# A change to a kernel

A Trainium2 kernel in Tile for eight cores. Each change is traced through the code before it is run; then its result is given, and at the end why.

## The inputs

From the reference program:

~~~python
D_MODEL = 1024
BATCH = 1
SEQ = 512
DEPTH = 2
N_MIXERS = 2
N_SSD = (DEPTH + 1) // 2
N_GMLP = DEPTH // 2
SSD_EXPAND = 2
SSD_INNER = SSD_EXPAND * D_MODEL
SSD_HEADDIM = 64
SSD_HEADS = SSD_INNER // SSD_HEADDIM
SSD_GROUPS = 8
SSD_STATE = 128
SSD_CONV_DIM = SSD_INNER + 2 * SSD_GROUPS * SSD_STATE
SSD_IN_DIM = 2 * SSD_INNER + 2 * SSD_GROUPS * SSD_STATE + SSD_HEADS
CONV_K = 4
CHUNK = 128
DT_MIN = 0.001
DT_MAX = 0.1
GMLP_INNER = 2 * D_MODEL
GMLP_GROUPS = 16
GMLP_GROUP_DIM = GMLP_INNER // GMLP_GROUPS
GMLP_CHUNK = 128
FFN_DIM = int(math.ceil((8 * D_MODEL / 3) / 256) * 256)
PLE_DIM = 256
RMS_EPS = 1e-6
LN_EPS = 1e-5
kernel_name = 'hybrid_ssd_gmlp_trunk'
_first_inputs = setup_float32
_narrow_inputs = setup_float32
~~~

The reference program's inputs, by name, type and shape, before any split over the cores:

~~~text
x: bfloat16 [1, 512, 1024]
p: bfloat16 [2, 1, 512, 256]
norm_mix: bfloat16 [2, 1024]
norm_ffn: bfloat16 [2, 1024]
ssd_w_in: bfloat16 [1, 1024, 6176]
ssd_conv_w: bfloat16 [1, 4, 4096]
ssd_conv_b: bfloat16 [1, 4096]
ssd_dt_bias: bfloat16 [1, 32]
ssd_a_log: bfloat16 [1, 32]
ssd_d: bfloat16 [1, 32]
ssd_norm_w: bfloat16 [1, 2048]
ssd_w_out: bfloat16 [1, 2048, 1024]
gmlp_w_in: bfloat16 [1, 1024, 4096]
gmlp_b_in: bfloat16 [1, 4096]
gmlp_ln_w: bfloat16 [1, 2048]
gmlp_ln_b: bfloat16 [1, 2048]
gmlp_w_s: bfloat16 [1, 16, 128, 128]
gmlp_b_s: bfloat16 [1, 16, 128]
gmlp_w_out: bfloat16 [1, 2048, 1024]
ffn_w_gate: bfloat16 [2, 1024, 2816]
ffn_w_up: bfloat16 [2, 1024, 2816]
ffn_w_down: bfloat16 [2, 2816, 1024]
ple_w_proj: bfloat16 [2, 256, 1024]
ple_norm: bfloat16 [2, 1024]
ple_gate_norm: bfloat16 [2, 1024]
ple_w_gate: bfloat16 [2, 1024, 1024]
final_norm: bfloat16 [1024]
~~~

## The kernel

This version passes the check below. Parts that the changes do not touch are left out, as marked.

~~~python
from concourse import mybir
import concourse.bass as bass
BF = mybir.dt.bfloat16
HF = mybir.dt.float16
F32 = mybir.dt.float32
ALU = mybir.AluOpType
ACT = mybir.ActivationFunctionType
# ... lines 8 to 14 stand in the diff
        "ssd_a_log": (None, W8),
        "ssd_d": (None, W8),
        "ssd_norm_w": (None, W8),
        "ssd_w_out": (None, W8, None),
        "gmlp_ln_w": (None, W8),
        "gmlp_ln_b": (None, W8),
        "gmlp_w_s": (None, W8, None, None),
        "gmlp_b_s": (None, W8, None),
        "gmlp_w_out": (None, W8, None),
        "ffn_w_gate": (None, None, W8),
        "ffn_w_up": (None, None, W8),
        "ffn_w_down": (None, W8, None),
    }
def kernel(tc, ins, outs):
# ... lines 29 to 35 stand in the diff
            earlier.ins.name,
            mybir.DependencyInfo(mybir.DependencyClass.Sync, mybir.DependencyReason.DATA),
            reason="issue order",
# ... lines 39 to 55 stand in the diff
            return pools[-1].tile(shape, dt, name=name)
        def et(shape, dt=BF, name=None):
            return ep.tile(shape, dt, name=name)
        def pt(shape, dt=F32, tag="a", name="pa"):
            return ps.tile(shape, dt, tag=tag, name=name, bufs={"a": 4, "t": 2, "s": 2}[tag])
        xr = et([128, 4, 1024], name="xr")
# ... lines 62 to 64 left out
        S.dma_start(out=vr0[:], in_=r2(ins["norm_mix"][0:1, :]))
        nc.sync.dma_start(out=xr[:, 0:2, :], in_=xin[:, 0:2, :])
        onesf = ct([128, 128], name="onesf")
# ... lines 68 to 70 left out
        ident = ct([128, 128], name="ident")
        P.affine_select(out=ident[:], in_=onesf[:], pattern=[[-1, 128]], compare_op=ALU.is_equal, fill=0.0, base=0, channel_multiplier=1)
        w_in = ins["ssd_w_in"][0]
        pid = nc.sync.partition_id()
# ... lines 75 to 87 left out
        P.dma_start(out=hv[:, 0, :], in_=ins["ssd_dt_bias"][0:1, :].to_broadcast((128, 4)))
        P.dma_start(out=hv[:, 1, :], in_=ins["ssd_a_log"][0:1, :].to_broadcast((128, 4)))
        vr1 = ct([22, 128], name="vr1")
# ... lines 91 to 93 left out
        P.dma_start(out=vr1[8:12, :], in_=cw[:, bass.ds(gpid * 128 + 2048, 128)])
        P.dma_start(out=vr1[12:16, :], in_=cw[:, bass.ds(gpid * 128 + 3072, 128)])
        P.dma_start(out=vr1[16:18, :], in_=r2(ins["ssd_conv_b"][:, bass.ds(gpid * 256, 256)]))
        P.dma_start(out=vr1[18:19, :], in_=ins["ssd_conv_b"][:, bass.ds(gpid * 128 + 2048, 128)])
        P.dma_start(out=vr1[19:20, :], in_=ins["ssd_conv_b"][:, bass.ds(gpid * 128 + 3072, 128)])
        P.dma_start(out=vr1[20:22, :], in_=r2(ins["ssd_norm_w"]))
        P.dma_start(out=hv[:, 2, :], in_=ins["ssd_d"][0:1, :].to_broadcast((128, 4)))
        tri = ct([128, 128], name="tri")
        P.affine_select(out=tri[:], in_=onesf[:], pattern=[[1, 128]], compare_op=ALU.is_ge, fill=0.0, base=0, channel_multiplier=-1)
        stri = ct([128, 128], name="stri")
        P.affine_select(out=stri[:], in_=onesf[:], pattern=[[-1, 128]], compare_op=ALU.is_gt, fill=0.0, base=0, channel_multiplier=1)
        mhalf = ct([128, 64], F32, name="mhalf")
        V.memset(mhalf[:], -0.5)
        def rsqrt(dst, src):
            p, n = src.shape
            P.tensor_tensor(dst, src, mhalf[0:p, 0:n], ALU.pow)
        xo = et([64, 1024], name="xo")
        po = et([64, 2, 256], name="po")
        vr2 = ct([68, 128], name="vr2")
        def late_rows():
            for j in range(4):
                P.dma_start(out=xo[16 * j : 16 * j + 16, :], in_=ins["x"][0][bass.ds(gpid * 16 + 128 * j, 16), :])
            P.dma_start(out=vr2[0:8, :], in_=r2(ins["norm_mix"][1:2, :]))
            P.dma_start(out=vr2[8:24, :], in_=r2(ins["norm_ffn"]))
            P.dma_start(out=vr2[24:40, :], in_=r2(ins["ple_norm"]))
            P.dma_start(out=vr2[40:56, :], in_=r2(ins["ple_gate_norm"]))
            P.dma_start(out=vr2[56:64, :], in_=ins["final_norm"][:].rearrange("(k c) -> k c", c=128))
            P.dma_start(out=vr2[64:66, :], in_=r2(ins["gmlp_b_in"][:, bass.ds(gpid * 256, 256)]))
            P.dma_start(out=vr2[66:68, :], in_=r2(ins["gmlp_ln_w"]))
            for j in range(4):
                P.dma_start(out=po[16 * j : 16 * j + 16, :, :], in_=ins["p"][:, 0, bass.ds(gpid * 16 + 128 * j, 16), :].rearrange("l t d -> t l d"))
        wo = et([128, 2, 1024], name="wo")
        nc.sync.dma_start(out=wo[:], in_=ins["ssd_w_out"][0].rearrange("(m p) c -> p m c", p=128))
        wg, wu, wd, wpg, wpp = [], [], [], [], []
        def load_ffn(l):
            g = ct([128, 8, 352], name=f"wg{l}")
            d1 = nc.sync.dma_start(out=g[:], in_=ins["ffn_w_gate"][l].rearrange("(k p) c -> p k c", p=128))
            u = ct([128, 8, 352], name=f"wu{l}")
            nc.sync.dma_start(out=u[:], in_=ins["ffn_w_up"][l].rearrange("(k p) c -> p k c", p=128))
            d = ct([128, 3, 1024], name=f"wd{l}")
            nc.sync.dma_start(out=d[:, 0:2, :], in_=ins["ffn_w_down"][l][0:256, :].rearrange("(k p) c -> p k c", p=128))
            nc.sync.dma_start(out=d[0:96, 2, :], in_=ins["ffn_w_down"][l][256:352, :])
            wg.append(g), wu.append(u), wd.append(d)
        def load_ple(l):
            pp = ct([128, 2, 1024], name=f"wpp{l}")
            nc.sync.dma_start(out=pp[:], in_=ins["ple_w_proj"][l].rearrange("(k p) c -> p k c", p=128))
            pg = ct([128, 8, 1024], name=f"wpg{l}")
# ... lines 141 to 152 stand in the diff
        nc.sync.dma_start(out=bvv[:], in_=ins["gmlp_b_in"][:, bass.ds(pid * 256 + 2048, 256)])
        bsr = ct([1, 2, 128], name="bsr")
# ... lines 155 to 177 stand in the diff
                sem = sems.pop(0)
                inc = cc.remote_dma_broadcast_einops(dst, src, remote_sem=sem, **kw)
                cc.wait_inc(sem, inc, acquire=[dst])
            pwm = pt([128, 256], F32, "s", "pss")
            for i in range(14):
                T.matmul(pwm[:], onesf[:], warm[:], start=True, stop=True)
# ... lines 184 to 187 left out
            vec1 = ct([128, 22], F32, name="vec1")
            vec = ct([128, 68], F32, name="vec")
            nmix = [nm0[:], vec[:, 0:8]]
            nffn = [vec[:, 8:16], vec[:, 16:24]]
            nple = [vec[:, 24:32], vec[:, 32:40]]
            nplg = [vec[:, 40:48], vec[:, 48:56]]
            nfin = vec[:, 56:64]
            def vecs(dst, src):
                n = dst.shape[1]
                pv = pt([128, n], BF, "t", "pt")
                T.transpose(pv[:], src[:], ident[0:n, 0:n])
                V.tensor_copy(dst[:], pv[:])
            identf = ct([128, 128], F32, name="identf")
# ... lines 201 to 203 left out
            hnT = et([128, 8, 512], HF, name="hnT")
            pre = et([128, 4, 515], HF, name="pre")
            V.memset(pre[:, :, 0:3], 0.0)
            rsb = et([128, 512], F32, name="rsb")
            ssx = ct([128, 4], F32, name="ssx")
            rsx = ct([128, 4], F32, name="rsx")
            def x_half(q):
                for j in (2 * q, 2 * q + 1):
                    sqx = wk.tile([128, 1024], BF, name="sqx")
                    if j % 2 == 0:
# ... lines 214 to 219 stand in the diff
                pb = pt([128, 256], F32, "s", "pss")
# ... lines 221 to 246 stand in the diff
                        ident[:].rearrange("p (h c) -> p h c", c=64),
                        hv[:, 2, 2 * m : 2 * m + 2].unsqueeze(2).to_broadcast((128, 2, 64)),
                        ALU.mult,
                    )
            dt = ct([128, 4, 4], F32, name="dt")
            dab = ct([128, 4, 4], name="dab")
            sm = ct([128, 4, 12], F32, name="sm")
            Lm = et([128, 4, 512], name="Lm")
            bc4 = lambda a: a.unsqueeze(1).to_broadcast((128, 2, 4))
            def decay(q):
                sl = slice(2 * q, 2 * q + 2)
                pd = pt([128, 2, 4], F32, "s", "pss")
                for jj in range(2):
# ... lines 260 to 265 stand in the diff
                V.tensor_tensor(v[:], v[:], bc4(hv[:, 0, :]), ALU.add)
                V.scalar_tensor_tensor(na[:], v[:], -1.0, v[:], ALU.mult, ALU.min)
                S.activation(na[:], na[:], ACT.Exp)
# ... lines 269 to 280 stand in the diff
                    V.tensor_tensor(
                        rh[:],
                        tri[:].unsqueeze(1).to_broadcast((128, 4, 128)),
# ... lines 284 to 292 stand in the diff
            h = ct([128, 8, 64], F32, name="h")
            pT = ct([128, 4, 64], name="pT")
            def own_rows():
                px = pt([128, 8, 64], BF, "t", "pt")
                for o in range(8):
                    T.transpose(px[:, o, :], xo[:, 128 * o : 128 * o + 128], ident[0:64, 0:64])
                V.tensor_copy(h[:], px[:])
                px = pt([128, 4, 64], BF, "t", "pt")
                for l in range(2):
                    for k in range(2):
                        T.transpose(px[:, 2 * l + k, :], po[:, l, 128 * k : 128 * k + 128], ident[0:64, 0:64])
                V.tensor_copy(pT[:], px[:])
            xbc = et([128, 4, 512], HF, name="xbc")
# ... lines 306 to 319 stand in the diff
                    pp = pt([128, N])
# ... lines 321 to 332 stand in the diff
                cs = slice(128 * j, 128 * j + 128)
                B, C = xbc[:, 2, cs], xbc[:, 3, cs]
                ptk = pt([128, 384], HF, "t", "pt")
                for c in range(3):
                    T.transpose(ptk[:, 128 * c : 128 * c + 128], xbc[:, c, cs], identh[:])
                pcb = pt([128, 128], F32, "s", "pss")
                T.matmul(pcb[:], B, C, start=True, stop=True)
                cbm = wk.tile([128, 128], BF, name="cbm")
                V.tensor_tensor(cbm[:], pcb[:], tri[:], ALU.mult)
                wm = wk.tile([128, 4, 128], BF, name="wm")
                V.tensor_tensor(wm[:], Lm[:, j, :].rearrange("p (h l) -> p h l", l=128), cbm[:].unsqueeze(1).to_broadcast((128, 4, 128)), ALU.mult)
                xd = wk.tile([128, 256], BF, name="xd")
                V.tensor_tensor(h4(xd[:]), h4(ptk[:, 0:256]), hb(dt[:, j, :]), ALU.mult)
                xe = wk.tile([128, 256], BF, name="xe")
# ... lines 347 to 352 stand in the diff
                    for hh in (2 * m, 2 * m + 1):
                        T.matmul(py[:, 64 * hh : 64 * hh + 64], wm[:, hh, :], xd[:, 64 * hh : 64 * hh + 64], start=False, stop=True, skip_group_check=True)
                if j > 0:
                    pyo = pt([128, 256])
                    T.matmul(pyo[:], C, st[:, j, :], start=True, stop=True)
                if j < 3:
                    pst = pt([128, 256])
                    T.matmul(pst[:], bt[:], xe[:], start=True, stop=True)
                    if j == 0:
                        V.tensor_copy(st[:, 1, :], pst[:])
                    else:
# ... lines 364 to 369 stand in the diff
                    V.tensor_tensor(h4(y1[:]), h4(pyo[:]), hb(sm[:, j, 0:4]), ALU.mult)
                    V.tensor_tensor(y1[:], y1[:], py[:], ALU.add)
                    V.tensor_tensor(g[:], y1[:], sz[:, j, :], ALU.mult)
                else:
                    V.tensor_tensor(g[:], py[:], sz[:, j, :], ALU.mult)
                gs = wk.tile([128, 256], BF, name="gs")
                ss = wk.tile([128, 1], F32, name="gss")
                S.activation(gs[:], g[:], ACT.Square, accum_out=ss[:])
                V.tensor_scalar(ss[:], ss[:], 1.0 / 256, 1e-5, ALU.mult, ALU.add)
# ... lines 379 to 417 stand in the diff
                    T.matmul(pn[:], sq[:, o, :], onesf[:, 0:1], start=o == 0, stop=o == 7)
                rs = wk.tile([nt, 1], F32, name="nrs")
# ... lines 420 to 461 stand in the diff
                for o in range(8):
                    for k in range(2):
# ... lines 464 to 504 stand in the diff
                rws = wk.tile([1, 2, 2, 128], BF, name="rws")
                rwf = wk.tile([1, 2, 128], F32, name="rwf")
# ... lines 507 to 512 stand in the diff
                    T.matmul(pc[:, g, :], lnbr[:, gs], rws[:, 0, g, :], start=True, stop=False)
# ... lines 514 to 586 stand in the diff
                    pf = pt([16, 512])
                    for o in range(4):
                        T.matmul(pf[:, 128 * o : 128 * o + 128], hw[:, 4 * i + o, :], identf[:], start=True, stop=True)
                    if i:
# ... lines 591 to 653 stand in the diff
~~~

## The check

Each version is built for the chip and then run in the instruction-level simulator with its race detector on. The run must end, and the outputs must be finite and agree with the reference within bounds. A version can fail by a data race, a semaphore race, a deadlock, NaN or inf, wrong values, a read of memory that it has not written, or a refusal by the build. The simulator fills memory that was never written with NaN and refuses most reads of bytes that still belong to an earlier tile. Tile gives a tile its slot at its first write; tiles of one tag take their slots in the order in which the code first writes them, while other ready work may be reordered; a deadlock over slots is found when the kernel is built.

## Change 1, to the kernel above

~~~diff
--- before.py
+++ after.py
@@ -8,7 +8,36 @@
 AX = mybir.AxisListType
 G = [list(range(8))]
 W8 = ("core_a", "core_b", "hbm")
-PARTS = [(0, 1), (1, 1), (2, 1), (3, 1)]
+NP = 4
+BUFS = {"esq": 1, "ew": 1, "rws": 1, "rwf": 1, "a2s": 3, "hns": 4, "nsq": 4, "nhw": 3, "nrs": 4, "hg": 3, "pth": 3, "pbase": 3, "sg": 3}
+SSD_TILES = ("sqx", "rh", "dtv", "dtn", "cbm", "wm", "xd", "xe", "bt", "sd", "g", "y1", "gs", "gss", "gn")
+class Steps:
+    def __init__(self):
+        self.now, self.live, self.done = 0.0, [], {}
+    def add(self, gen, prio):
+        self.live.append([gen, prio, self.now, None])
+    def fire(self, name, lat=0.0):
+        self.done[name] = self.now + lat
+    def run(self):
+        while self.live:
+            for th in self.live:
+                if th[3] is not None and th[3] in self.done:
+                    th[2], th[3] = max(th[2], self.done[th[3]]), None
+            free = [th for th in self.live if th[3] is None]
+            self.now = max(self.now, min(th[2] for th in free))
+            th = min((th for th in free if th[2] <= self.now), key=lambda th: (th[1], th[2]))
+            try:
+                r = next(th[0])
+            except StopIteration:
+                self.live.remove(th)
+                continue
+            if isinstance(r, str):
+                th[3] = r
+                continue
+            self.now += r[0]
+            th[2] = self.now + r[1]
+            if len(r) > 2:
+                th[1] = r[2]
 def input_shard_spec():
     return {
         "ssd_dt_bias": (None, W8),
@@ -29,7 +58,6 @@
     nc = tc.nc
     V, S, P, T = nc.vector, nc.scalar, nc.gpsimd, nc.tensor
     out = outs[0]
-    NP = len(PARTS)
     def dep(later, earlier):
         tc.add_manual_dep(
             later.ins,
@@ -39,17 +67,17 @@
         )
     with (
         tc.sbuf_pool(name="const", bufs=1) as cp,
-        tc.sbuf_pool(name="common", bufs=2) as common,
+        tc.sbuf_pool(name="common", bufs=3) as common,
         tc.psum_pool(name="ps", bufs=1) as ps,
     ):
         pools = [cp]
+        late_cm = []
         tmp_cm = tc.sbuf_pool(name="tmp0", bufs=2)
-        tmps = [tmp_cm.__enter__()]
+        tmp0 = tmp_cm.__enter__()
         class wk:
             @staticmethod
             def tile(shape, dt, name):
-                pool = common if name in ("a2s", "nsq", "nhw", "nrs", "hns") else tmps[-1]
-                return pool.tile(shape, dt, name=name)
+                return (tmp0 if name in SSD_TILES else common).tile(shape, dt, name=name, bufs=BUFS.get(name, 2))
         early_cm = tc.sbuf_pool(name="early", bufs=1)
         ep = early_cm.__enter__()
         def ct(shape, dt=BF, name=None):
@@ -141,12 +169,17 @@
             for q in range(2):
                 nc.sync.dma_start(out=pg[:, 4 * q : 4 * q + 4, :], in_=ins["ple_w_gate"][l].rearrange("(k p) c -> p k c", p=128)[:, 4 * q : 4 * q + 4, :])
             wpp.append(pp), wpg.append(pg)
+        def load_gmlp():
+            wgi = ct([128, 8, 512], name="wgi")
+            gin = ins["gmlp_w_in"][0]
+            nc.sync.dma_start(out=wgi[:, :, 256:512], in_=gin[:, bass.ds(pid * 256 + 2048, 256)].rearrange("(k p) c -> p k c", p=128))
+            nc.sync.dma_start(out=wgi[:, :, 0:256], in_=gin[:, bass.ds(pid * 256, 256)].rearrange("(k p) c -> p k c", p=128))
+            wgo = ct([128, 2, 1024], name="wgo")
+            nc.sync.dma_start(out=wgo[:], in_=ins["gmlp_w_out"][0].rearrange("(m p) c -> p m c", p=128))
+            return wgi, wgo
+        gw = []
         load_ffn(0)
         load_ple(0)
-        wgi = ct([128, 8, 512], name="wgi")
-        gin = ins["gmlp_w_in"][0]
-        nc.sync.dma_start(out=wgi[:, :, 256:512], in_=gin[:, bass.ds(pid * 256 + 2048, 256)].rearrange("(k p) c -> p k c", p=128))
-        nc.sync.dma_start(out=wgi[:, :, 0:256], in_=gin[:, bass.ds(pid * 256, 256)].rearrange("(k p) c -> p k c", p=128))
         wsn = ct([128, 2, 128], name="wsn")
         nc.sync.dma_start(out=wsn[:], in_=ins["gmlp_w_s"][0].rearrange("g t s -> t g s"))
         bvv = ct([1, 256], name="bvv")
@@ -155,23 +188,19 @@
         nc.sync.dma_start(out=bsr[:], in_=ins["gmlp_b_s"][:])
         lnbr = ct([1, 256], name="lnbr")
         nc.sync.dma_start(out=lnbr[:], in_=ins["gmlp_ln_b"][:])
-        wgo = ct([128, 2, 1024], name="wgo")
-        nc.sync.dma_start(out=wgo[:], in_=ins["gmlp_w_out"][0].rearrange("(m p) c -> p m c", p=128))
         a2a_d, ag_d, st_d, fin_d = {}, {}, {}, {}
         shared = []
-        fin = ct([64, 8, 1024], name="fin")
-        for q, (j0, nj) in enumerate(PARTS):
-            nt = 16 * nj
+        for q in range(NP):
             for s in range(4):
                 if s < 2:
-                    a2a_d[s, q] = ct([128, 8, 8 * nt], HF if s == 0 else BF, name=f"a2a{s}_{q}")
-                    ag_d[s, q] = ct([128, 8, 8, nt], HF, name=f"ag{s}_{q}")
+                    a2a_d[s, q] = ct([128, 8, 128], HF if s == 0 else BF, name=f"a2a{s}_{q}")
+                    ag_d[s, q] = ct([128, 8, 8, 16], HF, name=f"ag{s}_{q}")
                     shared += [a2a_d[s, q][:], ag_d[s, q][:]]
                 else:
                     a2a_d[s, q], ag_d[s, q] = a2a_d[1, q], ag_d[s - 2, q]
-            st_d[q] = ct([128, 8, nj, 6], F32, name=f"st{q}")
-            fin_d[q] = fin[16 * q : 16 * q + 16]
-            shared += [st_d[q][:], fin_d[q]]
+            st_d[q] = ct([128, 8, 6], F32, name=f"st{q}")
+            fin_d[q] = ag_d[0, q][:].rearrange("p r o t -> p (r o t)").bitcast(BF)
+            shared.append(st_d[q][:])
         with tc.collective(replica_groups=G, shared_outs=shared, sems=9 * NP) as cc:
             sems = list(cc.sems)
             def send(dst, src, **kw):
@@ -214,6 +243,21 @@
                         S.activation(sqx[:], xr[:, j, :], ACT.Square, accum_out=ssx[:, j : j + 1])
                     else:
                         V.scalar_tensor_tensor(sqx[:], xr[:, j, :], 1.0, xr[:, j, :], ALU.mult, ALU.mult, accum_out=ssx[:, j : j + 1])
+                for k2 in range(4):
+                    px = pt([128, 2, 256], BF, "t", "pt")
+                    for kk in range(2):
+                        k = 2 * k2 + kk
+                        for jj in range(2):
+                            T.transpose(px[:, kk, 128 * jj : 128 * jj + 128], xr[:, 2 * q + jj, 128 * k : 128 * k + 128], ident[:])
+                    yield 0.26, 0
+                    for kk in range(2):
+                        k = 2 * k2 + kk
+                        dst = hnT[:, k, 256 * q : 256 * q + 256]
+                        if kk == 0:
+                            V.tensor_scalar(dst, px[:, kk, :], nmix[0][:, k : k + 1], None, ALU.mult)
+                        else:
+                            S.activation(dst, px[:, kk, :], ACT.Copy, scale=nmix[0][:, k : k + 1])
+            def x_rs(q):
                 sl = slice(2 * q, 2 * q + 2)
                 V.tensor_scalar(rsx[:, sl], ssx[:, sl], 1.0 / 1024, 1e-6, ALU.mult, ALU.add)
                 rsqrt(rsx[:, sl], rsx[:, sl])
@@ -221,26 +265,17 @@
                 for jj in range(2):
                     T.matmul(pb[:, 128 * jj : 128 * jj + 128], rsx[:, 2 * q + jj : 2 * q + jj + 1].to_broadcast((128, 128)), identf[:], start=True, stop=True)
                 S.copy(rsb[:, 256 * q : 256 * q + 256], pb[:])
-                for k2 in range(4):
-                    px = pt([128, 2, 256], BF, "t", "pt")
-                    for kk in range(2):
-                        k = 2 * k2 + kk
-                        for jj in range(2):
-                            T.transpose(px[:, kk, 128 * jj : 128 * jj + 128], xr[:, 2 * q + jj, 128 * k : 128 * k + 128], ident[:])
-                    for kk in range(2):
-                        k = 2 * k2 + kk
-                        dst = hnT[:, k, 256 * q : 256 * q + 256]
-                        if kk == 0:
-                            V.tensor_scalar(dst, px[:, kk, :], nmix[0][:, k : k + 1], None, ALU.mult)
-                        else:
-                            S.activation(dst, px[:, kk, :], ACT.Copy, scale=nmix[0][:, k : k + 1])
             dg = et([128, 4, 4, 128], HF, name="dg")
             dD = et([128, 2, 128], HF, name="dD")
             aneg = ct([128, 4], F32, name="aneg")
             def conv_setup():
                 for c in range(4):
-                    for t in range(4):
-                        P.tensor_scalar(dg[:, c, t, :], ident[:], vec1[:, 4 * c + t : 4 * c + t + 1], None, ALU.mult)
+                    (P if c % 2 else V).tensor_tensor(
+                        dg[:, c, :, :],
+                        ident[:].unsqueeze(1).to_broadcast((128, 4, 128)),
+                        vec1[:, 4 * c : 4 * c + 4].unsqueeze(2).to_broadcast((128, 4, 128)),
+                        ALU.mult,
+                    )
                 for m in range(2):
                     P.tensor_tensor(
                         dD[:, m, :].rearrange("p (h c) -> p h c", c=64),
@@ -260,6 +295,7 @@
                     j = 2 * q + jj
                     for k in range(8):
                         T.matmul(pd[:, jj, :], hnT[:, k, 128 * j : 128 * j + 128], wdt[:, k, :], start=k == 0, stop=k == 7)
+                x_rs(q)
                 v = wk.tile([128, 2, 4], F32, name="dtv")
                 na = wk.tile([128, 2, 4], F32, name="dtn")
                 V.tensor_tensor(v[:], pd[:], rsx[:, sl].unsqueeze(2).to_broadcast((128, 2, 4)), ALU.mult)
@@ -269,12 +305,14 @@
                 S.activation(na[:], na[:], ACT.Ln, bias=1.0)
                 V.scalar_tensor_tensor(dt[:, sl, :], v[:], 0.0, na[:], ALU.max, ALU.add)
                 V.tensor_tensor(dab[:, sl, :], dt[:, sl, :], bc4(aneg[:]), ALU.mult)
+                yield 0.6, 3.2
                 pm = pt([128, 2, 12], F32, "s", "pss")
                 for jj in range(2):
                     j = 2 * q + jj
                     for i, mt in enumerate((tri, stri, onesf)):
                         T.matmul(pm[:, jj, 4 * i : 4 * i + 4], mt[:], dab[:, j, :], start=True, stop=True)
                 S.activation(sm[:, sl, :], pm[:], ACT.Exp)
+                rhs = []
                 for jj in range(2):
                     j = 2 * q + jj
                     rh = wk.tile([128, 4, 128], BF, name="rh")
@@ -284,9 +322,14 @@
                         dab[:, j, :].unsqueeze(2).to_broadcast((128, 4, 128)),
                         ALU.mult,
                     )
+                    rhs.append(rh)
+                yield 0.15, 0.9
+                for jj in range(2):
                     pl = pt([128, 512])
-                    T.matmul(pl[:], stri[:], rh[:], start=True, stop=True)
-                    S.activation(Lm[:, j, :], pl[:], ACT.Exp)
+                    T.matmul(pl[:], stri[:], rhs[jj][:], start=True, stop=True)
+                    S.activation(Lm[:, 2 * q + jj, :], pl[:], ACT.Exp)
+                    yield 0.27, 0.3
+                E.fire(f"decay{q}", 0.6)
             def aneg_setup():
                 S.activation(aneg[:], hv[:, 1, :], ACT.Exp)
                 V.tensor_scalar(aneg[:], aneg[:], -1.0, None, ALU.mult)
@@ -306,14 +349,15 @@
             sz = et([128, 4, 256], F32, name="sz")
             yT = et([128, 2, 512], HF, name="yT")
             st = et([128, 5, 256], name="st")
-            def in_xbc(q):
+            def in_xbc(q, cs):
                 t0, N = 256 * q, 256
-                for c in range(4):
+                for c in cs:
                     w = (wx[:, :, 0:128], wx[:, :, 128:256], wb[:], wc[:])[c]
                     pp = pt([128, N])
                     for k in range(8):
                         T.matmul(pp[:], w[:, k, :], hnT[:, k, t0 : t0 + N], start=k == 0, stop=k == 7)
                     V.tensor_tensor(pre[:, c, 3 + t0 : 3 + t0 + N], pp[:], rsb[:, t0 : t0 + N], ALU.mult)
+                    yield 1.05, 0
             def conv(q):
                 t0, N = 256 * q, 256
                 for c in range(4):
@@ -321,12 +365,14 @@
                     for t in range(4):
                         T.matmul(pp[:], dg[:, c, t, :], pre[:, c, t0 + t : t0 + t + N], start=t == 0, stop=t == 3)
                     S.activation(xbc[:, c, t0 : t0 + N], pp[:], ACT.Silu, bias=vec1[:, 16 + c : 17 + c])
+                    yield 0.53, 0
             def in_z(q):
                 for j in (2 * q, 2 * q + 1):
                     pp = pt([128, 256])
                     for k in range(8):
                         T.matmul(pp[:], hnT[:, k, 128 * j : 128 * j + 128], wz[:, k, :], start=k == 0, stop=k == 7)
                     S.activation(sz[:, j, :], pp[:], ACT.Silu, scale=rsx[:, j : j + 1])
+                    yield 1.05, 0
             hb = lambda a: a.unsqueeze(2).to_broadcast((128, 4, 64))
             h4 = lambda a: a.rearrange("p (h c) -> p h c", c=64)
             def ssd_chunk(j):
@@ -347,6 +393,9 @@
                 P.tensor_tensor(h4(xe[:]), h4(xd[:]), hb(sm[:, j, 4:8]), ALU.mult)
                 bt = wk.tile([128, 128], BF, name="bt")
                 S.copy(bt[:], ptk[:, 256:384])
+                yield 0.35, 1.7
+                if j > 0:
+                    yield f"st{j}"
                 py = pt([128, 256])
                 for m in range(2):
                     T.matmul(py[:, 128 * m : 128 * m + 128], xbc[:, m, cs], dD[:, m, :], start=True, stop=False, skip_group_check=True)
@@ -364,6 +413,7 @@
                         sd = wk.tile([128, 256], F32, name="sd")
                         P.tensor_tensor(h4(sd[:]), h4(st[:, j, :]), hb(sm[:, j, 8:12]), ALU.mult)
                         V.tensor_tensor(st[:, j + 1, :], sd[:], pst[:], ALU.add)
+                    E.fire(f"st{j + 1}", 1.2)
                 g = wk.tile([128, 256], F32, name="g")
                 if j > 0:
                     y1 = wk.tile([128, 256], F32, name="y1")
@@ -379,39 +429,43 @@
                 rsqrt(ss[:], ss[:])
                 gn = wk.tile([128, 256], HF, name="gn")
                 V.tensor_scalar(gn[:], g[:], ss[:], None, ALU.mult)
+                yield 0.65, 3.4
                 pg = pt([128, 2, 128], HF, "t", "pt")
                 for m in range(2):
                     T.transpose(pg[:, m, :], gn[:, 128 * m : 128 * m + 128], identh[:])
                 for m in range(2):
                     V.tensor_scalar(yT[:, m, cs], pg[:, m, :], vec1[:, 20 + m : 21 + m], None, ALU.mult)
+                yield 0.13, 0.7
             def partial_send(s, q, rows, movs):
-                j0, nj = PARTS[q]
-                nt, N = 16 * nj, 128 * nj
-                src = wk.tile([128, 8, 8, nt], HF if s == 0 else BF, "a2s")
-                per = 512 // N
-                for o2 in range(8 // per):
-                    pp = pt([128, per, N])
-                    for oo in range(per):
-                        o = per * o2 + oo
+                src = wk.tile([128, 8, 8, 16], HF if s == 0 else BF, "a2s")
+                for o2 in range(2):
+                    pp = pt([128, 4, 128])
+                    for oo in range(4):
+                        o = 4 * o2 + oo
                         for i, (w, mv) in enumerate(zip(rows, movs)):
                             T.matmul(pp[:, oo, :], w[:, 128 * o : 128 * o + 128], mv, start=i == 0, stop=i == len(movs) - 1)
-                    dst = src[:, :, per * o2 : per * o2 + per, :].rearrange("p s o t -> p o s t")
-                    sv = pp[:].rearrange("p o (s t) -> p o s t", t=nt)
+                    dst = src[:, :, 4 * o2 : 4 * o2 + 4, :].rearrange("p s o t -> p o s t")
+                    sv = pp[:].rearrange("p o (s t) -> p o s t", t=16)
                     if o2 % 2:
                         S.copy(dst, sv)
                     else:
                         V.tensor_copy(dst, sv)
+                    if o2 == 0:
+                        yield 0.265 * len(movs), 0
                 send(a2a_d[s, q][:], src[:].rearrange("p s o t -> p s (o t)"), rearrange="R p S f -> S p R f")
+                yield 0.265 * len(movs), 3.6, q / 10
             def rows_of(q):
-                j0, nj = PARTS[q]
-                return h[:, :, 16 * j0 : 16 * (j0 + nj)]
+                return h[:, :, 16 * q : 16 * q + 16]
             def reduce_rows(s, q):
-                nt = 16 * PARTS[q][1]
-                pp = pt([128, 8, nt])
+                pp = pt([128, 8, 16])
                 for r in range(8):
                     T.matmul(pp[:].rearrange("p o t -> p (o t)"), ident[:], a2a_d[s, q][:, r, :], start=r == 0, stop=r == 7)
                 hr = rows_of(q)
                 V.tensor_tensor(hr, hr, pp[:], ALU.add)
+            def square_rows(q):
+                sq = wk.tile([128, 8, 16], BF, name="nsq")
+                S.activation(sq[:], rows_of(q), ACT.Square)
+                return sq
             def token_rs(sq, nt):
                 pn = pt([nt, 1], F32, "s", "pss")
                 for o in range(8):
@@ -420,42 +474,39 @@
                 V.tensor_scalar(rs[:], pn[:], 1.0 / 1024, 1e-6, ALU.mult, ALU.add)
                 rsqrt(rs[:], rs[:])
                 return rs
-            def token_rstd(sq, nt):
-                rs = token_rs(sq, nt)
+            def spread(rs, nt):
                 pb = pt([128, nt], F32, "s", "pss")
                 T.matmul(pb[:], rs[:].to_broadcast((nt, 128)), identf[0:nt, 0:nt], start=True, stop=True)
                 return pb
-            def norm_rows(q, w, name):
-                nt = 16 * PARTS[q][1]
+            def norm_send(s, q, w):
                 hr = rows_of(q)
-                sq = wk.tile([128, 8, nt], BF, name="nsq")
-                S.activation(sq[:], hr, ACT.Square)
-                hw = wk.tile([128, 8, nt], F32, name="nhw")
-                P.tensor_tensor(hw[:], hr, w.unsqueeze(2).to_broadcast((128, 8, nt)), ALU.mult)
-                rs = token_rstd(sq, nt)
-                hn = wk.tile([128, 8, nt], HF, name=name)
-                V.tensor_tensor(hn[:], hw[:], rs[:].unsqueeze(1).to_broadcast((128, 8, nt)), ALU.mult)
-                return hn
-            def norm_send(s, q, w):
-                hn = norm_rows(q, w, "hns")
-                d = ag_d[s, q]
-                send(d[:].rearrange("p r o t -> p r (o t)"), hn[:].rearrange("p o t -> p (o t)"), repeat="R p f -> S p R f")
+                sq = square_rows(q)
+                hw = wk.tile([128, 8, 16], F32, name="nhw")
+                P.tensor_tensor(hw[:], hr, w.unsqueeze(2).to_broadcast((128, 8, 16)), ALU.mult)
+                yield 0.1, 1.0
+                rs = token_rs(sq, 16)
+                yield 0.25, 1.2
+                pb = spread(rs, 16)
+                hn = wk.tile([128, 8, 16], HF, name="hns")
+                V.tensor_tensor(hn[:], hw[:], pb[:].unsqueeze(1).to_broadcast((128, 8, 16)), ALU.mult)
+                send(ag_d[s, q][:].rearrange("p r o t -> p r (o t)"), hn[:].rearrange("p o t -> p (o t)"), repeat="R p f -> S p R f")
+                yield 0.1, 2.6, 2 + s + q / 10
             def ffn(l, s_in, s_out, q):
-                nt, N = 16 * PARTS[q][1], 128 * PARTS[q][1]
                 d = ag_d[s_in, q]
-                mid = wk.tile([128, 3, N], BF, name="mid")
+                mid = wk.tile([128, 3, 128], BF, name="mid")
                 for t in range(3):
                     M = 128 if t < 2 else 96
-                    pgu = pt([128, 2, N])
+                    pgu = pt([128, 2, 128])
                     for i, w in enumerate((wg[l], wu[l])):
                         for k in range(8):
                             T.matmul(pgu[:M, i, :], w[:, k, 128 * t : 128 * t + M], d[:, :, k, :], start=k == 0, stop=k == 7)
-                    sg = wk.tile([128, N], F32, name="sg")
+                    sg = wk.tile([128, 128], F32, name="sg")
                     S.activation(sg[:M, :], pgu[:M, 0, :], ACT.Silu)
                     V.tensor_tensor(mid[:M, t, :], sg[:M, :], pgu[:M, 1, :], ALU.mult)
+                    yield 1.05, 0.9 if t == 2 else 0
                 rows = [wd[l][:, 0, :], wd[l][:, 1, :], wd[l][0:96, 2, :]]
                 movs = [mid[:, 0, :], mid[:, 1, :], mid[0:96, 2, :]]
-                partial_send(s_out, q, rows, movs)
+                yield from partial_send(s_out, q, rows, movs)
             eh = ct([128, 2, 8, 64], F32, name="eh")
             def ple_embed(l):
                 pe = pt([128, 8, 64])
@@ -464,41 +515,44 @@
                         T.matmul(pe[:, o, :], wpp[l][:, k, 128 * o : 128 * o + 128], pT[:, 2 * l + k, :], start=k == 0, stop=k == 1)
                 sq = wk.tile([128, 8, 64], BF, name="esq")
                 S.activation(sq[:], pe[:], ACT.Square)
-                rs = token_rstd(sq, 64)
                 ew = wk.tile([128, 8, 64], F32, name="ew")
                 V.scalar_tensor_tensor(ew[:], pe[:], 0.5, nple[l].unsqueeze(2).to_broadcast((128, 8, 64)), ALU.mult, ALU.mult)
-                V.tensor_tensor(eh[:, l, :, :], ew[:], rs[:].unsqueeze(1).to_broadcast((128, 8, 64)), ALU.mult)
+                yield 0.55, 1.0
+                rs = token_rs(sq, 64)
+                yield 0.25, 1.2
+                pb = spread(rs, 64)
+                V.tensor_tensor(eh[:, l, :, :], ew[:], pb[:].unsqueeze(1).to_broadcast((128, 8, 64)), ALU.mult)
+                yield 0.1, 0
             def ple(l, q):
-                j0, nj = PARTS[q]
-                nt = 16 * nj
                 hr = rows_of(q)
-                hg = wk.tile([128, 8, nt], HF, name="hg")
-                V.scalar_tensor_tensor(hg[:], hr, 1.0 / 16, nplg[l].unsqueeze(2).to_broadcast((128, 8, nt)), ALU.mult, ALU.mult)
-                sq = wk.tile([128, 8, nt], BF, name="nsq")
-                S.activation(sq[:], hr, ACT.Square)
-                e = eh[:, l, :, 16 * j0 : 16 * (j0 + nj)]
-                base = wk.tile([128, 8, nt], F32, name="pbase")
-                pp = pt([128, 8, nt])
+                hg = wk.tile([128, 8, 16], HF, name="hg")
+                V.scalar_tensor_tensor(hg[:], hr, 1.0 / 16, nplg[l].unsqueeze(2).to_broadcast((128, 8, 16)), ALU.mult, ALU.mult)
+                sq = square_rows(q)
+                e = eh[:, l, :, 16 * q : 16 * q + 16]
+                base = wk.tile([128, 8, 16], F32, name="pbase")
+                P.tensor_tensor(base[:], hr, e, ALU.add)
+                yield 0.53, 1.1
+                rs = token_rs(sq, 16)
+                pp = pt([128, 8, 16])
                 for o in range(8):
                     for k in range(8):
                         T.matmul(pp[:, o, :], wpg[l][:, k, 128 * o : 128 * o + 128], hg[:, k, :], start=k == 0, stop=k == 7)
-                rs = token_rstd(sq, nt)
-                rb = wk.tile([128, nt], F32, name="prb")
-                S.copy(rb[:], rs[:])
-                P.tensor_tensor(base[:], hr, e, ALU.add)
-                th = wk.tile([128, 8, nt], F32, name="pth")
-                V.tensor_tensor(th[:], pp[:], rb[:].unsqueeze(1).to_broadcast((128, 8, nt)), ALU.mult)
+                pb = spread(rs, 16)
+                rb = wk.tile([128, 16], F32, name="prb")
+                S.copy(rb[:], pb[:])
+                th = wk.tile([128, 8, 16], F32, name="pth")
+                V.tensor_tensor(th[:], pp[:], rb[:].unsqueeze(1).to_broadcast((128, 8, 16)), ALU.mult)
                 S.activation(th[:], th[:], ACT.Tanh, scale=8.0)
                 V.tensor_tensor(th[:], th[:], e, ALU.mult)
                 V.tensor_tensor(hr, base[:], th[:], ALU.add)
             wsT = ct([128, 2, 128], name="wsT")
             Cg = ct([128, 2, 128], F32, name="Cg")
-            epsc = ct([128, 1], F32, name="epsc")
             def gmlp_setup():
                 pw = pt([128, 2, 128], BF, "t", "pt")
                 for g in range(2):
                     T.transpose(pw[:, g, :], wsn[:, g, :], ident[:])
                 V.tensor_tensor(wsT[:], pw[:], tri[:].unsqueeze(1).to_broadcast((128, 2, 128)), ALU.mult)
+                yield 0.15, 0.8
                 prs = pt([128, 2, 128], F32, "s", "pss")
                 for g in range(2):
                     T.matmul(prs[0:1, g, :], onesf[:, 0:1], wsT[:, g, :], start=True, stop=True)
@@ -507,6 +561,7 @@
                 V.tensor_copy(rwf[:], prs[0:1, :, :])
                 V.tensor_copy(rws[:, 0, :, :], rwf[:])
                 V.tensor_tensor(rws[:, 1, :, :], rwf[:], rws[:, 0, :, :], ALU.subtract)
+                yield 0.15, 1.2
                 pc = pt([128, 2, 128], F32, "s", "pss")
                 for g in range(2):
                     gs = slice(128 * g, 128 * g + 128)
@@ -514,73 +569,56 @@
                     T.matmul(pc[:, g, :], lnbr[:, gs], rws[:, 1, g, :], start=False, stop=False)
                     T.matmul(pc[:, g, :], onesf[0:1, :], bsr[:, g, :], start=False, stop=True)
                 V.tensor_copy(Cg[:], pc[:])
-            vvs, uus = {}, {}
-            def gmlp_v(q):
-                j0, nj = PARTS[q]
+                yield 0.4, 0
+            def gmlp(q):
                 d = ag_d[1, q]
-                vv = wk.tile([128, nj, 256], F32, name="vv")
-                bst = wk.tile([128, nj, 6], F32, name="bst")
-                for jj in range(nj):
-                    dc = wk.tile([128, 8, 128], HF, name="dc")
-                    V.tensor_copy(
-                        dc[:].rearrange("p k (r i) -> p k r i", i=16),
-                        d[:, :, :, 16 * jj : 16 * jj + 16].rearrange("p r k i -> p k r i"),
-                    )
-                    pp = pt([128, 256])
+                wgi, wgo = gw
+                dc = wk.tile([128, 8, 128], HF, name="dc")
+                V.tensor_copy(dc[:].rearrange("p k (r i) -> p k r i", i=16), d[:].rearrange("p r k i -> p k r i"))
+                uu = wk.tile([128, 2, 128], BF, name="uu")
+                def u_part(g):
+                    pu = pt([128, 128])
                     for k in range(8):
-                        T.matmul(pp[:], dc[:, k, :], wgi[:, k, 256:512], start=k == 0, stop=False)
-                    T.matmul(pp[:], onesf[0:1, :], bvv[:], start=False, stop=True)
-                    S.activation(vv[:, jj, :], pp[:], ACT.Gelu)
-                    V.bn_stats(bst[:, jj, :], vv[:, jj, :])
-                send(st_d[q][:].rearrange("p r j s -> p r (j s)"), bst[:].rearrange("p j s -> p (j s)"), repeat="R p f -> S p R f")
-                vvs[q] = vv
-            def gmlp_u(q):
-                j0, nj = PARTS[q]
-                N = 128 * nj
-                d = ag_d[1, q]
-                uu = wk.tile([128, 2, N], BF, name="uu")
-                pu = pt([128, 2, N])
+                        T.matmul(pu[:], wgi[:, k, 128 * g : 128 * g + 128], d[:, :, k, :], start=k == 0, stop=k == 7)
+                    S.activation(uu[:, g, :], pu[:], ACT.Gelu, bias=vec[:, 64 + g : 65 + g])
+                u_part(0)
+                yield 0.53, 0.3
+                vv = wk.tile([128, 256], F32, name="vv")
+                bst = wk.tile([128, 6], F32, name="bst")
+                pp = pt([128, 256])
+                for k in range(8):
+                    T.matmul(pp[:], dc[:, k, :], wgi[:, k, 256:512], start=k == 0, stop=False)
+                T.matmul(pp[:], onesf[0:1, :], bvv[:], start=False, stop=True)
+                S.activation(vv[:], pp[:], ACT.Gelu)
+                V.bn_stats(bst[:], vv[:])
+                send(st_d[q][:], bst[:], repeat="R p f -> S p R f")
+                yield 1.2, 0
+                u_part(1)
+                yield 0.53, 2.9, q / 10
+                mv = wk.tile([128, 2], F32, name="mv")
+                rs = wk.tile([128, 1], F32, name="lrs")
+                V.bn_aggr(mv[:], st_d[q][:].rearrange("p r s -> p (r s)"))
+                V.tensor_scalar(rs[:], mv[:, 1:2], 1e-5, None, ALU.add)
+                rsqrt(rs[:], rs[:])
+                vn = wk.tile([128, 256], BF, name="vn")
+                V.tensor_scalar(vn[:], vv[:], mv[:, 0:1], rs[:], ALU.subtract, ALU.mult)
+                yield 0, 1.9
+                pm = pt([128, 2, 128])
                 for g in range(2):
-                    for k in range(8):
-                        T.matmul(pu[:, g, :], wgi[:, k, 128 * g : 128 * g + 128], d[:, :, k, :], start=k == 0, stop=k == 7)
-                    S.activation(
-                        uu[:, g, :].rearrange("p (j r i) -> p r j i", j=nj, i=16),
-                        pu[:, g, :].rearrange("p (r j i) -> p r j i", j=nj, i=16),
-                        ACT.Gelu,
-                        bias=vec[:, 64 + g : 65 + g],
-                    )
-                uus[q] = uu
-            def gmlp_mix(q):
-                j0, nj = PARTS[q]
-                N = 128 * nj
-                vv, uu = vvs[q], uus[q]
-                mv = wk.tile([128, nj, 2], F32, name="mv")
-                rs = wk.tile([128, nj], F32, name="lrs")
-                vn = wk.tile([128, nj, 256], BF, name="vn")
-                agg = wk.tile([128, nj, 8, 6], F32, name="agg")
-                V.tensor_copy(agg[:], st_d[q][:].rearrange("p r j s -> p j r s"))
-                for jj in range(nj):
-                    V.bn_aggr(mv[:, jj, :], agg[:, jj, :, :].rearrange("p r s -> p (r s)"))
-                V.tensor_scalar(rs[:], mv[:, :, 1], 1e-5, None, ALU.add)
-                rsqrt(rs[:], rs[:])
-                for jj in range(nj):
-                    V.tensor_scalar(vn[:, jj, :], vv[:, jj, :], mv[:, jj, 0:1], rs[:, jj : jj + 1], ALU.subtract, ALU.mult)
-                gm = wk.tile([128, 2, N], BF, name="gm")
+                    T.matmul(pm[:, g, :], vn[:, 128 * g : 128 * g + 128], wsT[:, g, :], start=True, stop=True)
+                gm = wk.tile([128, 2, 128], BF, name="gm")
+                m1 = wk.tile([128, 2, 128], F32, name="m1")
                 for g in range(2):
-                    pm = pt([128, nj, 128])
-                    for jj in range(nj):
-                        T.matmul(pm[:, jj, :], vn[:, jj, 128 * g : 128 * g + 128], wsT[:, g, :], start=True, stop=True)
-                    m1 = wk.tile([128, nj, 128], F32, name="m1")
-                    V.scalar_tensor_tensor(m1[:], pm[:], vec[:, 66 + g : 67 + g], Cg[:, g, :].unsqueeze(1).to_broadcast((128, nj, 128)), ALU.mult, ALU.add)
-                    V.tensor_tensor(gm[:, g, :], m1[:].rearrange("p j t -> p (j t)"), uu[:, g, :], ALU.mult)
-                movs = [gm[:, g, :].rearrange("p (j r i) -> p r j i", j=nj, i=16) for g in range(2)]
-                partial_send(2, q, [wgo[:, g, :] for g in range(2)], movs)
+                    V.scalar_tensor_tensor(m1[:, g, :], pm[:, g, :], vec[:, 66 + g : 67 + g], Cg[:, g, :], ALU.mult, ALU.add)
+                V.tensor_tensor(gm[:], m1[:], uu[:], ALU.mult)
+                yield 0.14, 1.2
+                yield from partial_send(2, q, [wgo[:, g, :] for g in range(2)], [gm[:, g, :] for g in range(2)])
             def final_rows(q):
                 hr = rows_of(q)
                 hw = wk.tile([128, 8, 16], F32, name="nhw")
                 P.tensor_tensor(hw[:], hr, nfin.unsqueeze(2).to_broadcast((128, 8, 16)), ALU.mult)
-                sq = wk.tile([128, 8, 16], BF, name="nsq")
-                S.activation(sq[:], hr, ACT.Square)
+                sq = square_rows(q)
+                yield 0.1, 1.0
                 rs = token_rs(sq, 16)
                 ot = wk.tile([16, 1024], BF, name="ot")
                 for i in range(2):
@@ -591,63 +629,84 @@
                         S.activation(ot[:, 512:1024], pf[:], ACT.Copy, scale=rs[:])
                     else:
                         V.tensor_scalar(ot[:, 0:512], pf[:], rs[:], None, ALU.mult)
-                send(fin_d[q], ot[:], repeat="R p f -> S p R f")
-                nc.sync.dma_start(out=out[0, 128 * q : 128 * q + 128, :].rearrange("(r i) d -> i r d", i=16), in_=fin_d[q])
-            def out_proj(q):
-                j0, nj = PARTS[q]
-                movs = [yT[:, m, 128 * j0 : 128 * (j0 + nj)].rearrange("p (j r i) -> p r j i", j=nj, i=16) for m in range(2)]
-                partial_send(0, q, [wo[:, m, :] for m in range(2)], movs)
-            x_half(0)
-            aneg_setup()
-            decay(0)
-            in_xbc(0)
-            x_half(1)
-            decay(1)
-            vecs(vec1, vr1)
-            conv_setup()
-            conv(0)
-            in_z(0)
-            in_xbc(1)
-            late_rows()
-            for j in range(2):
-                ssd_chunk(j)
-                out_proj(j)
-            conv(1)
-            in_z(1)
-            for j in range(2, 4):
-                ssd_chunk(j)
-                out_proj(j)
-            vecs(vec, vr2)
-            own_rows()
-            early_cm.__exit__(None, None, None)
-            tmp_cm.__exit__(None, None, None)
-            tmp_cm = tc.sbuf_pool(name="tmp1", bufs=2, reuse_waits="tile")
-            tmps.append(tmp_cm.__enter__())
-            late_cm = tc.sbuf_pool(name="late", bufs=1, reuse_waits="tile")
-            pools.append(late_cm.__enter__())
-            load_ffn(1)
-            load_ple(1)
+                send(fin_d[q], ot[:], repeat="R p f -> S (R p) f")
+                nc.sync.dma_start(out=out[0, 128 * q : 128 * q + 128, :], in_=fin_d[q])
+                yield 2.3, 0
+            E = Steps()
+            def front():
+                yield from x_half(0)
+                E.fire("x0", 0.4)
+                yield from in_xbc(0, (0, 1))
+                yield from x_half(1)
+                E.fire("x1", 0.4)
+                vecs(vec1, vr1)
+                conv_setup()
+                yield from in_xbc(0, (2, 3))
+                yield from conv(0)
+                E.fire("conv0", 0.4)
+                late_rows()
+                yield from in_z(0)
+                yield from in_xbc(1, (0, 1, 2, 3))
+                yield from conv(1)
+                E.fire("conv1", 0.4)
+                yield from in_z(1)
+                vecs(vec, vr2)
+                own_rows()
+                E.fire("own", 0.4)
+                yield 0.6, 0
+            def decay_thread(q):
+                yield f"x{q}"
+                if q == 0:
+                    aneg_setup()
+                yield from decay(q)
+            left = [0, 1, 2, 3]
+            def part(q):
+                yield f"conv{q // 2}"
+                yield f"decay{q // 2}"
+                yield from ssd_chunk(q)
+                yield from partial_send(0, q, [wo[:, m, :] for m in range(2)], [yT[:, m, 128 * q : 128 * q + 128] for m in range(2)])
+                left.remove(q)
+                if not left:
+                    switch()
+                yield "own"
+                reduce_rows(0, q)
+                yield from norm_send(0, q, nffn[0])
+                yield "late"
+                yield from ffn(0, 0, 1, q)
+                yield "embed0"
+                reduce_rows(1, q)
+                yield from ple(0, q)
+                yield 1.9, 3.0
+                yield from norm_send(1, q, nmix[1])
+                yield from gmlp(q)
+                reduce_rows(2, q)
+                yield from norm_send(2, q, nffn[1])
+                yield from ffn(1, 2, 3, q)
+                reduce_rows(3, q)
+                yield from ple(1, q)
+                yield 1.9, 3.0
+                yield from final_rows(q)
+            def switch():
+                early_cm.__exit__(None, None, None)
+                tmp_cm.__exit__(None, None, None)
+                late_cm.append(tc.sbuf_pool(name="late", bufs=1, reuse_waits="tile"))
+                pools.append(late_cm[0].__enter__())
+                gw.extend(load_gmlp())
+                load_ffn(1)
+                load_ple(1)
+                E.fire("late")
+            def embed_thread():
+                yield "late"
+                yield from ple_embed(0)
+                E.fire("embed0")
+                yield from gmlp_setup()
+                yield 0, 15
+                yield from ple_embed(1)
+            E.add(front(), 8)
+            for q in range(2):
+                E.add(decay_thread(q), -1)
             for q in range(NP):
-                reduce_rows(0, q)
-                norm_send(0, q, nffn[0])
-            ple_embed(0)
-            gmlp_setup()
-            for q in range(NP):
-                ffn(0, 0, 1, q)
-                reduce_rows(1, q)
-                ple(0, q)
-                norm_send(1, q, nmix[1])
-            ple_embed(1)
-            for q in range(NP):
-                gmlp_v(q)
-                gmlp_u(q)
-                gmlp_mix(q)
-                reduce_rows(2, q)
-                norm_send(2, q, nffn[1])
-            for q in range(NP):
-                ffn(1, 2, 3, q)
-                reduce_rows(3, q)
-                ple(1, q)
-                final_rows(q)
-            late_cm.__exit__(None, None, None)
-            tmp_cm.__exit__(None, None, None)
+                E.add(part(q), 1 + q / 10)
+            E.add(embed_thread(), 0.9)
+            E.run()
+            late_cm[0].__exit__(None, None, None)
~~~

### Trace

1. The diff, hunk by hunk.
- Header: `NP = 4`, `BUFS`, `SSD_TILES` and the `Steps` class replace `PARTS`. Trace order is now chosen at build time by priority and estimated time.
- Pools: `common` gets bufs=3, and `wk.tile` routes names to `tmp0` or `common` with per-name bufs.
- Weights: `load_gmlp` moves `wgi` and `wgo` to the late pool, held in `gw`.
- Exchange buffers: `fin` goes; `fin_d[q]` becomes a bf16 view [128, 1024] of `ag_d[0, q]`. `st_d` loses its unit dimension.
- `x_half` becomes a generator without the rstd part; that part, which writes `rsx` and `rsb`, is the new `x_rs(q)`.
- `conv_setup`: four wide products, split over P and V.
- `decay` calls `x_rs(q)` after the `pd` matmuls, collects `rhs`, and yields.
- `in_xbc`, `conv`, `in_z`, `ssd_chunk`, `partial_send`, `norm_send`, `ffn`, `ple`, `ple_embed`, `gmlp_setup`, `gmlp` and `final_rows` yield.
- The tail: threads `front` (priority 8), `decay_thread` (-1), `part` (1 to 1.3) and `embed_thread` (0.9), plus `switch`.

2. Part-size simplification. With 16 rows per part, `a2a_d` stays [128, 8, 128] and `ag_d` [128, 8, 8, 16]. `yT[:, m, 128*q : 128*q+128]` replaces a rearrange whose j was 1, so the column order is the same. `pp = pt([128, 4, 128])` is 512 fp32, one bank. No difference here.

3. Does the new `fin_d` overwrite bytes a peer still reads? `ag_d[2, q]` is `ag_d[0, q]`, read by `ffn(1, 2, 3, q)`. A core sends its final rows only after `reduce_rows(3, q)`, which needs `a2a_d[3, q]` blocks from all eight cores. Each such block is computed from `mid`, whose three tiles consume every read of `d` on that core. So `cc.wait_inc(sem, inc, acquire=[dst])` on the a2a orders it. Placement: source R writes partitions 16R to 16R+15, and token 128q + 16R + p matches `gpid * 16 + 128 * j`. Closed.

4. Are the operands of `conv_setup` legal? `dg[:, c, :, :]` is [128, 4, 128], `ident` and `vec1` are broadcast, and all are in SBUF. P touches no PSUM. It follows `vecs(vec1, vr1)` in `front`. Closed.

5. How does `Steps.run` start? All threads are ready at 0 and are picked by (priority, time). `decay_thread(0)` and `(1)` go first and yield "x0" and "x1". `embed_thread` yields "late". The four `part` threads yield "conv0", "conv0", "conv1", "conv1". Only `front` is then free.

6. `front` runs `x_half(0)`. Each `yield 0.26, 0` stands between the transposes and the copies, so there are four yields: now = 0.26, 0.52, 0.78, 1.04. At each of these "x0" is not in `E.done`, so `decay_thread(0)` stays blocked.

7. The fifth `next` on `front`, at now = 1.04, finishes the last two copies, ends `x_half(0)`, and executes `E.fire("x0", 0.4)`. That call only stores done["x0"] = 1.44 and does not suspend. The same `next` enters `yield from in_xbc(0, (0, 1))`.

8. Within that same `next`, c = 0 does the eight matmuls and then
`V.tensor_tensor(pre[:, c, 3 + t0 : 3 + t0 + N], pp[:], rsb[:, t0 : t0 + N], ALU.mult)`
with t0 = 0 and N = 256. Only afterwards comes `yield 1.05, 0`, making now = 2.09.
Question: who has written `rsb[:, 0:256]` by then? `rsb = et([128, 512], F32, name="rsb")` only allocates it. The only writer is `S.copy(rsb[:, 256 * q : 256 * q + 256], pb[:])`, which now stands in `x_rs`. The only call of `x_rs` is in `decay(q)`, ahead of its first yield.

9. When does `decay(0)` run? At now = 2.09 the loop sees "x0" done, sets its time to 1.44, and picks it for priority -1. So `x_rs(0)` is traced after the c = 0 read. Before the change `x_half` itself wrote `rsb` ahead of `in_xbc(0)`; that order is lost for this one read. Tile tracks the later copy as a write after a read, so no dependency makes the read wait for it. `pre[:, 0, 3:259]` is formed from bytes nobody wrote. The tile is not even first-written yet, so this holds on every schedule.

10. Is the hole wider? c = 1 is traced at 2.69, after `x_rs(0)`. `x1` fires in the `next` that also traces c = 2 of half 0, which reads only columns 0 to 255. `decay(1)` runs at about 5.83, well before `in_xbc(1)`. So exactly one read is uncovered.

11. Do `rh` slots cycle? `decay(0)` writes two `rh` near 6.4 and reads the second near 8.4. `decay(1)` writes its pair near 9.8. With bufs 2, never more than two are live in trace order. Closed.

12. Could `ssd_chunk` read `sz` too early? For j = 0, `in_z(0)` traces its first half in the `next` that fires "conv0". For j = 1, the second half runs while both chunks sit in their 1.7 wait. Parts 2 and 3 follow the same pattern with `in_z(1)`, and at most two of `wm`, `xd`, `xe`, `bt` are live. Closed.

13. Does `switch` close `early` before `own_rows` reads `xo` and `po`? With "conv1" fired at T, `front` traces `in_z(1)` up to about T + 2.8 and then `own_rows`. Chunk 3 must still pass its second section, the 3.4 wait and `partial_send`, so `switch` comes later. Closed.

14. `gw` is filled in `switch` before `E.fire("late")`, and `gmlp` runs past `yield "late"`. `eh[:, 0]` is behind "embed0". For layer 1, `ple_embed(1)` follows a 15 wait at priority 0.9, while `ple(1, q)` sits behind several exchanges; its margin was not traced to the end.

15. Weighing. Step 8 is certain and is met in the first in-projection. The exchange aliasing and slot rotations hold. The expected first failure is the read of `rsb[:, 0:256]` before any write. NaN in `pre` would be only its consequence, since the read itself is refused.

Verdict before the run: it reads memory that it has not written, or goes out of bounds (chance of passing: 4 in 100).

### Result

The version read memory that it had not written, or went out of bounds.

~~~text
concourse.bass_interp.WorkerFailure: Worker process crashed during simulation: 1 (exit code 1), 2 (exit code 1), 3 (exit code 1), 4 (exit code 1), 5 (exit code 1), 6 (exit code 1), 7 (exit code 1), 8 (exit code 1)
Worker 1 raised RuntimeError: Attempt to read data for sbuf tensor rsb_229 (id: 61) accessed memory that's uninitialized
(The other workers' errors are in this exception's `raised`, and on stderr.)
~~~

## Trying a fix

Step 8 found this fault: the uninitialized tensor `rsb_229` (id 61 in the message of worker 1) is `rsb`, read for c = 0 ahead of `x_rs(0)`. A repair can make `front` wait for that call. A name fired after `x_rs(q)` keeps the call behind the `pd` matmuls and relies on no time estimate.

~~~diff
--- before.py
+++ after.py
@@ -297,4 +297,5 @@
                         T.matmul(pd[:, jj, :], hnT[:, k, 128 * j : 128 * j + 128], wdt[:, k, :], start=k == 0, stop=k == 7)
                 x_rs(q)
+                E.fire(f"rs{q}")
                 v = wk.tile([128, 2, 4], F32, name="dtv")
                 na = wk.tile([128, 2, 4], F32, name="dtn")
@@ -637,4 +638,5 @@
                 yield from x_half(0)
                 E.fire("x0", 0.4)
+                yield "rs0"
                 yield from in_xbc(0, (0, 1))
                 yield from x_half(1)
~~~

`front` stops at "rs0" with "x0" in `done`, so `decay_thread(0)` is free at 1.44 and traces `x_rs(0)` before `in_xbc` resumes at 2.04. `decay(1)` still comes near 6.4, long before `in_xbc(1)`. Re-timed by hand, `sz`, `rh` and `own_rows` keep their order. No tile or semaphore is added. The remaining risk is a fault hidden by the first: space in the late pool, slots held across yields, or a race on the aliased exchange buffers. Chance of passing: 73 in 100.

The patched version passed the check.

The run confirms the cause: with `yield "rs0"` the check passes; the patched version was not run on a chip. It cures the fault. It gives up that the c = 0 pass of `in_xbc(0, (0, 1))` is traced ahead of `aneg_setup` and the first section of `decay(0)`. "rs1" is fired but nobody waits for it, so `in_xbc(1, (0, 1, 2, 3))` still relies on the time estimates, as does `ple(1, q)` on `ple_embed(1)`.

## Why change 1 failed

Tile derives a read's dependencies from the accesses traced before it, so a producer that is traced later gives the read nothing to wait for, on any schedule. The rule comes from Tile's access tracking and from the code of `Steps.run`. Before the change `x_half(0)` held both the copy and its inputs and was called ahead of `in_xbc(0)`. On a chip. By the code, the multiply would scale `pre` by whatever those SBUF bytes held.

The trace in hindsight. The forecast was right. Steps 8 and 9 decided it. Step 14 left the margin of `ple_embed(1)` open; the patched version keeps that scheduling, so the pass covers it in the simulator.

To carry over. When straight-line tracing becomes generator threads, check for each producer moved to another thread that its write is still traced before the read. A consumer that yields on an event fired after the write makes this sure without time estimates; firing an event does not itself hand control over.
